# A change to a kernel

A Trainium2 kernel in raw Bass. Each change is traced through the code before it is run; then its result is given, and at the end why.

## The inputs

From the reference program:

~~~python
D_MODEL = 2048
BATCH = 1
SEQ = 256
DEPTH = 1
DEC_BATCH = 8
DEC_SEQ = 4
PAST_LEN = 2048
PAGE_SIZE = 128
N_HEADS = 16
HEAD_DIM = 64
ATTN_WIDTH = N_HEADS * HEAD_DIM
POOL_WIDTH = D_MODEL - ATTN_WIDTH
IN_WIDTH = 3 * ATTN_WIDTH + POOL_WIDTH
POOL_WINDOWS = (2, 4, 8, 16)
N_POOL_GROUPS = len(POOL_WINDOWS)
POOL_GROUP_WIDTH = POOL_WIDTH // N_POOL_GROUPS
POOL_BUF = max(POOL_WINDOWS) - 1
DILATED = ((128, 1), (512, 4), (2048, 16))
MAX_WINDOW = max(w for w, _ in DILATED)
QBLOCK = 128
NUM_BUCKETS = 32
MAX_DISTANCE = MAX_WINDOW
N_GROUPS = 4
EXPERTS_PER_GROUP = 4
N_EXPERTS = N_GROUPS * EXPERTS_PER_GROUP
TOP_K_INNER = 2
D_EXPERT = 512
EPS = 1e-6
SCALE = HEAD_DIM ** -0.5
NEG_INF = -1e30
kernel_name = 'hymba_pool_dilated_hmoe_step'
_drawn_inputs = setup_inputs
def setup_inputs(seed: int = 0) -> dict:
    key = jax.random.key(seed)
    ks = jax.random.split(key, 24)
    win_buf = min(MAX_WINDOW, PAST_LEN)
    nrm = jax.random.normal
    def w(k, shape, fan_in):
        return nrm(k, shape, jnp.float32) * fan_in ** -0.5
    return {
        'x_prompt': nrm(ks[0], (BATCH, SEQ, D_MODEL), jnp.float32),
        'x_sample': nrm(ks[1], (DEC_BATCH, DEC_SEQ, D_MODEL), jnp.float32),
        'cache_k': nrm(ks[2], (DEPTH, DEC_BATCH, win_buf, N_HEADS, HEAD_DIM), jnp.float32),
        'cache_v': nrm(ks[3], (DEPTH, DEC_BATCH, win_buf, N_HEADS, HEAD_DIM), jnp.float32),
        'state_pool': nrm(ks[4], (DEPTH, DEC_BATCH, POOL_BUF, POOL_WIDTH), jnp.float32),
        'rel_bias': 0.5 * nrm(ks[5], (NUM_BUCKETS, N_HEADS), jnp.float32),
        'ln1_w': 1.0 + 0.1 * nrm(ks[6], (DEPTH, D_MODEL), jnp.float32),
        'w_in': w(ks[7], (DEPTH, D_MODEL, IN_WIDTH), D_MODEL),
        'q_norm_w': 1.0 + 0.1 * nrm(ks[8], (DEPTH, HEAD_DIM), jnp.float32),
        'k_norm_w': 1.0 + 0.1 * nrm(ks[9], (DEPTH, HEAD_DIM), jnp.float32),
        'w_pool': w(ks[10], (DEPTH, N_POOL_GROUPS, POOL_GROUP_WIDTH, POOL_GROUP_WIDTH), POOL_GROUP_WIDTH),
        'pool_scale': 1.0 + 0.1 * nrm(ks[11], (DEPTH, POOL_WIDTH), jnp.float32),
        'w_o': w(ks[12], (DEPTH, D_MODEL, D_MODEL), D_MODEL),
        'ln2_w': 1.0 + 0.1 * nrm(ks[13], (DEPTH, D_MODEL), jnp.float32),
        'w_router_group': w(ks[14], (DEPTH, D_MODEL, N_GROUPS), D_MODEL),
        'b_router_group': 0.01 * nrm(ks[15], (DEPTH, N_GROUPS), jnp.float32),
        'w_router_expert': w(ks[16], (DEPTH, D_MODEL, N_EXPERTS), D_MODEL),
        'b_router_expert': 0.01 * nrm(ks[17], (DEPTH, N_EXPERTS), jnp.float32),
        'w_gate': w(ks[18], (DEPTH, N_EXPERTS, D_MODEL, D_EXPERT), D_MODEL),
        'w_up': w(ks[19], (DEPTH, N_EXPERTS, D_MODEL, D_EXPERT), D_MODEL),
        'w_down': w(ks[20], (DEPTH, N_EXPERTS, D_EXPERT, D_MODEL), D_EXPERT),
    }
def setup_inputs(seed=0):
    import zlib
    import numpy as np
    out = dict(_drawn_inputs(seed))
    spreads = {}
    factors = {'q_norm_w': 2.925, 'b_router_group': 64.0, 'b_router_expert': 9.675}
    for name, (base, spread) in spreads.items():
        noise = np.random.default_rng([zlib.crc32(name.encode()), seed]).standard_normal(out[name].shape)
        drawn = base * np.exp(spread * noise) if base else spread * noise
        out[name] = __import__('jax').numpy.asarray(drawn.astype(out[name].dtype))
    for name, factor in factors.items():
        out[name] = (out[name] * factor).astype(out[name].dtype)
    return out
~~~

## The kernel

This version passes the check below. Parts that the changes do not touch are left out, as marked.

~~~python
from contextlib import ExitStack
import math
import numpy as np
import concourse.bass as bass
from concourse import mybir
from concourse.alu_op_type import AluOpType as ALU
F32 = mybir.dt.float32
I32 = mybir.dt.int32
ACT = mybir.ActivationFunctionType
AX = mybir.AxisListType
P = 128
D = 2048
DC = D // P
SEQ, DEC_B, DEC_T, PAST = 256, 8, 4, 2048
NS = DEC_B * DEC_T
TOK = SEQ + NS
CHUNKS = [(0, 128), (128, 128), (256, 32)]
H, HD = 16, 64
# ... lines 19 to 27 left out
EPS = 1e-6
SCALE = HD ** -0.5
# ... lines 30 to 39 left out
KEYS = NEAR + MID + FAR + NS
PASSES = 3
# ... lines 42 to 53 left out
def shape_constants():
# ... lines 55 to 76 left out
    rows, l = np.arange(SEQ)[:, None], np.arange(SEQ)[None]
# ... lines 78 to 92 left out
    eye = np.eye(P, dtype=np.float32)
# ... lines 94 to 99 left out
    for k, (t0, n) in enumerate(CHUNKS):
# ... lines 101 to 105 left out
class Steps:
    def __init__(self, eng, sem):
        self.eng, self.sem, self.n = eng, sem, 0
        self.turn = None
    def did(self, ins):
        ins.then_inc(self.sem, 1)
        self.n += 1
    def settle(self):
        self.eng.wait_ge(self.sem, self.n if self.turn is None else self.turn + self.n)
    def begin(self, turn, per):
        self.outer, self.per = self.n, per
# ... lines 117 to 124 left out
def build(nc, a, o, ctx):
    def sb(name, shape, dt=F32):
        return ctx.enter_context(nc.sbuf_tensor(name, shape, dt))
    def sem(name):
        return ctx.enter_context(nc.semaphore(name))
    ring = sb("ring", [P, SLOTS, SLOT])
    HT = sb("HT", [P, DC * TOK])
    X = sb("X", [P, 3 * D])
# ... lines 133 to 135 left out
    E = sb("E", [64, KEYS - NS + DEC_B * NS])
    Qbd = sb("Qbd", [P, 520])
    qTs = sb("qTs", [P, PAIRS, NS])
    stage = sb("stage", [P, 6, 256])
    sf = sb("sf", [MID, 128])
    stat = sb("stat", [P, 160])
    pidx = sb("pidx", [P, 40], I32)
    gS = sb("gS", [H, 384])
    gates = sb("gates", [P, 80])
    PS = ctx.enter_context(nc.psum_tensor("PS", [P, 8, TILE], F32))
    hT = HT[:, :].rearrange("p (c t) -> p c t", t=TOK)
    x_rows = X[:, :].rearrange("p (c d) -> p c d", d=D)
    z = Z[:, :].rearrange("p (c n) -> p c n", n=IN_W)
    eye, flip = eye2[:, 0:P], eye2[:, P:2 * P]
    ln1T, ln2T = small[:, 0:16], small[:, 16:32]
# ... lines 151 to 154 left out
    relS = small[:, 508:572]
    relP = small[0:33, 572:588]
# ... lines 157 to 159 left out
    KT = X[:, 0:1280].rearrange("p (a n) -> p a n", n=NEAR + NS)
    SB = X[0:64, 1280:1280 + KEYS]
    PTn, PTw = X[:, 1632:1696], X[0:NS, 1696:1760]
# ... lines 163 to 172 left out
    T = ring[:, 4, :].rearrange("p (h n) -> p h n", h=H)
    EC = KEYS - NS + DEC_B * NS
    c_one = ring[0:33, 5, 0:384]
    c_hot = ring[:, 5, 384:384 + EC]
    c_mask = ring[0:64, 5, 384 + EC:384 + 2 * EC]
# ... lines 178 to 184 left out
    GT = gates[:, 0:70].rearrange("p (n v) -> p n v", v=GV)
    GS = [gates[:, 70 + GV * n:70 + GV * (n + 1)] for n in range(2)]
    HTG = [HT[:, n * 2048:(n + 1) * 2048].rearrange("p (c t) -> p c t", t=P) for n in range(2)]
    XG = [X[:, n * D:(n + 1) * D] for n in range(2)]
    HN = Z[:, 0:2048]
    SIL, HID = Z[:, 3200:3712], Z[:, 3712:4224]
    HIDT = Z[:, 4224:4736].rearrange("p (f t) -> p f t", t=P)
    g_scr = nc.dram_tensor("g_scr", (H, 384), F32).ap()
    q_scr = nc.dram_tensor("q_scr", (NS, AW), F32).ap()
# ... lines 194 to 205 stand in the diff
    sT_done, sT_moved = sem("sT_done"), sem("sT_moved")
    d_done, d_moved, y_done, y_moved = sem("d_done"), sem("d_moved"), sem("y_done"), sem("y_moved")
    stage_ready = sem("stage_ready")
    pT, kt_turned, s_done = sem("pT"), sem("kt_turned"), sem("s_done")
    q_stored, near_in, near_v_in, near_v_used = sem("q_stored"), sem("near_in"), sem("near_v_in"), sem("near_v_used")
    mid_done, far_done, sf_turned, pads_ready = sem("mid_done"), sem("far_done"), sem("sf_turned"), sem("pads_ready")
    p_inv = sem("p_inv")
    pS, pPT, pO, sPT, sOT = (sem(n) for n in ("pS", "pPT", "pO", "sPT", "sOT"))
    qk_moved, ktn, p_exp, ppt_moved = (sem(n) for n in ("qk_moved", "ktn", "p_exp", "ppt_moved"))
    s_exp, pts_moved, os_moved, po_moved = (sem(n) for n in ("s_exp", "pts_moved", "os_moved", "po_moved"))
    qbd_ready, p_negmax, p_norm, s_negmax, s_inv, diag = (
        sem(n) for n in ("qbd_ready", "p_negmax", "p_norm", "s_negmax", "s_inv", "diag"))
    wo_done, wo_moved, s_sum = sem("wo_done"), sem("wo_moved"), sem("s_sum")
    rl_done, rl_moved, lgT_done, expd = sem("rl_done"), sem("rl_moved"), sem("lgT_done"), sem("expd")
    exp_in, oh_ready, rank_done, pm_ready, idx_done, idx_ready, gates_ready = (
        sem(n) for n in ("exp_in", "oh_ready", "rank_done", "pm_ready", "idx_done", "idx_ready", "gates_ready"))
    idx_copied, pool_turn, rows_ready = sem("idx_copied"), sem("pool_turn"), sem("rows_ready")
    x1_turned, x1_moved = sem("x1_turned"), sem("x1_moved")
    gathered = [sem(f"gathered{n}") for n in range(2)]
    scattered = [sem(f"scattered{n}") for n in range(2)]
    hn_ready, htg_turned, htg_moved, gs_ready, rms_in = (
        sem(n) for n in ("hn_ready", "htg_turned", "htg_moved", "gs_ready", "rms_in"))
    gate_done, up_done, sil_ready, hid_ready = sem("gate_done"), sem("up_done"), sem("sil_ready"), sem("hid_ready")
    hidT_done, hidT_moved, down_done, out_rows = sem("hidT_done"), sem("hidT_moved"), sem("down_done"), sem("out_rows")
    w_in_t = a["w_in"][0].rearrange("(c p) n -> p c n", p=P)
    w_o_t = a["w_o"][0].rearrange("(c p) n -> p c n", p=P)
    xp_t = a["x_prompt"][0].rearrange("(c p) d -> p c d", p=P)
    xs_t = a["x_sample"].rearrange("b t d -> (b t) d")
    def load_columns(sp, w_t, col, par):
        for half in range(2):
# ... lines 236 to 241 stand in the diff
    BASE_WO = [n + DEC_B for n in BASE_AT]
# ... lines 243 to 250 stand in the diff
        with sp.Fori(1, 4) as i:
            for par in range(2):
                sp.wait_ge(proj_done, 8 * i + (4 * par - 4))
                load_columns(sp, w_in_t, (2 * i + par) * TILE, par)
        sp.wait_ge(bias_moved, 3)
        sp.dma_start(ring[:, 5, 0:1792], a["c_pool"]).then_inc(landed[5], 16)
        sp.dma_start(ring[:, 5, 1792:3840].rearrange("p (g c e) -> p g c e", g=4, c=2),
                     a["w_pool"][0].rearrange("g (c p) e -> p g c e", p=P)).then_inc(state_in, 16)
        sp.wait_ge(h_turned, 12)
        sp.dma_start(state, a["state_pool"][0].rearrange("b r n -> (b r) n")).then_inc(state_in, 16)
        def keys_in(s, i, slot=None):
            slot = s if slot is None else slot
            rows = a["cache_k" if s < 2 else "cache_v"][0, bass.ds(i, 1)]
            if s % 2 == 0:
                sp.dma_start(ring[0:MID, slot, :], rows[:, PAST - 512:PAST - NEAR].rearrange(
                    "a (p j) h d -> p (a j h d)", j=4)).then_inc(landed[slot], 16)
            else:
                sp.dma_start(ring[0:FAR, slot, :].rearrange("p (j n) -> p j n", j=4),
                             rows[:, 0:PAST - 512].rearrange("a (p j) h d -> p (a j) (h d)", j=16)[:, 0:4, :]
# ... lines 270 to 272 left out
        def queries_in(i, slot=5):
            sp.dma_start(ring[0:MID, slot, :].unsqueeze(1), q_scr.rearrange("(b t) n -> b (t n)", t=DEC_T)[
                bass.ds(i, 1), :].unsqueeze(0).to_broadcast([MID, 1, SLOT])).then_inc(landed[slot], 16)
        def turn_loads(i, first=False, last=False):
            def free(which, n):
                sp.wait_ge(h_turned, 12)
# ... lines 279 to 293 left out
            if not last:
                free(far_done, i + 1)
                queries_in(i + 1)
                sp.wait_ge(h_turned, 12)
# ... lines 298 to 315 left out
        for par, frees in enumerate(((mid_done, far_done), (used[2], used[3]))):
# ... lines 317 to 324 left out
        sp.dma_start(z[:, 0:2, 0:D], xp_t).then_inc(x_again, 16)
        sp.dma_start(z[0:NS, 2, 0:D], xs_t).then_inc(x_again, 16)
# ... lines 327 to 357 left out
        sp.wait_ge(idx_ready, 1)
        most = sp.value_load(pidx[0:1, 28:29], min_val=0, max_val=TOK)
        with sp.If(most > P):
            with sp.Fori(1, PASSES) as c:
# ... lines 362 to 364 left out
    def _(pool):
        pool.dma_start(o["pool_sample"][0, :, 0:BUF - DEC_T, :], a["state_pool"][0, :, DEC_T:BUF, :]).then_inc(pstored, 16)
        pool.wait_ge(normed, 2)
        pool.dma_start(q_scr, z[0:NS, 2, 0:AW]).then_inc(q_stored, 16)
        pool.wait_ge(normed, 4)
        for n, name in ((1, "k"), (2, "v")):
            if n == 2:
                pool.wait_ge(z_moved, 3 + 18)
            pool.dma_start(o[f"{name}_prompt"][0, 0].rearrange("(c p) h d -> p c (h d)", p=P),
                           z[:, 0:2, n * AW:(n + 1) * AW]).then_inc(stored, 16)
            pool.dma_start(o[f"{name}_sample"][0].rearrange("b t h d -> (b t) (h d)"),
                           z[0:NS, 2, n * AW:(n + 1) * AW]).then_inc(stored, 16)
        pool.wait_ge(z_moved, 3 + 24)
# ... lines 378 to 381 left out
        with pool.Fori(0, PAIRS) as i:
            pool.wait_ge(pT, i + 1)
            for n, dst in ((0, st_q), (1, st_k), (2, st_v)):
                if n == 2:
                    pool.wait_ge(pO, i + 1)
                pool.tensor_copy(dst, z[:, 0:2, bass.ds(i * P + n * AW, P)]).then_inc(stage_ready, 1)
# ... lines 388 to 396 left out
        def experts(it):
            for n in range(2):
                stage_rows(it * 2 + n, 1, n, it * 4 + (2 * n + 3))
                pool.wait_ge(out_rows, it * 8 + (4 * n + 8))
                if n:
                    pool.wait_ge(scattered[0], it * 16 + 16)
                pool.sem_inc(pool_turn, 1)
# ... lines 404 to 408 left out
                pool.sem_inc(pool_turn, 1)
# ... lines 410 to 417 left out
        pool.wait_ge(idx_ready, 1)
# ... lines 419 to 421 left out
        with pool.If(most > P):
            with pool.Fori(1, PASSES) as c:
                with pool.Fori(0, 2) as j:
                    experts(c * 2 + j)
        for n in range(2):
            pool.wait_ge(gathered[n], 16 * 3)
    @block.scalar
# ... lines 429 to 447 stand in the diff
        act.dma_start(T, bass.AP(g_scr.tensor, 0, [[1, P], [384, H], [1, 256]])).then_inc(landed[4], 16)
        def block_out(i, q, done, turn0):
            act.wait_ge(done, 8 * i + (q + 1))
            act.wait_ge(zT_turned, 8 * i + (8 * turn0 + q + 1))
            act.activation(zTs[:, q % 2, :], PS[:, q % 2, 0:TOK], ACT.Copy).then_inc(zT_moved, 1)
        def z_out(i):
            for q in range(8):
                block_out(i, q, proj_done, 0)
                if q in (4, 7):
                    par = q // 7
                    act.wait_ge(zT_turned, 8 * i + (4 * par + 6))
                    for k, (t0, m) in enumerate(CHUNKS):
                        act.activation(z[0:m, k, bass.ds(i * 2 * TILE + par * TILE, TILE)],
                                       PS[0:m, 2 + k, :], ACT.Copy).then_inc(z_moved, 1)
        def head_roots(w):
            for part in range(2):
# ... lines 464 to 470 stand in the diff
        with act.Fori(2, 3) as i:
            z_out(i)
        head_roots(1)
        with act.Fori(3, 4) as i:
            z_out(i)
        act.wait_ge(sT_done, 1)
        act.activation(qTs[:, :, :], PS[:, 6, 0:256].rearrange("p (a t) -> p a t", t=NS), ACT.Copy,
                       scale=SCALE).then_inc(sT_moved, 1)
        act.activation(KT[:, :, NEAR:NEAR + NS], PS[:, 6, 256:512].rearrange("p (a t) -> p a t", t=NS),
                       ACT.Copy).then_inc(sT_moved, 1)
        for g in range(4):
            for eh in range(2):
                act.wait_ge(y_done, 2 * g + eh + 1)
                act.activation(hT[:, 8 + 2 * g + eh, :], PS[:, 4 + eh, 0:TOK], ACT.Identity,
                               scale=pscale[:, 2 * g + eh:2 * g + eh + 1]).then_inc(y_moved, 1)
        act.wait_ge(diag, 4)
        act.wait_ge(pads_ready, 2)
        with act.Fori(0, PAIRS) as i:
            for g in range(2):
                act.wait_ge(kt_turned, i * 2 + (g + 1))
                act.wait_ge(s_done, i + 1)
                act.activation(KT[:, 4 * g:4 * g + 4, 0:NEAR], PS[:, g, :].rearrange("p (a n) -> p a n", n=NEAR),
                               ACT.Copy).then_inc(ktn, 1)
            act.wait_ge(pT, i + 2)
            for par in range(2):
                r = slice(64 * par, 64 * par + 64)
                act.activation(qTz[par][r], PS[r, 6, 0:256], ACT.Copy, scale=SCALE).then_inc(qk_moved, 1)
            act.activation(kTp, PS[:, 6, 256:512], ACT.Copy).then_inc(qk_moved, 1)
            def prompt_exp(par):
                act.wait_ge(p_negmax, i * 2 + (par + 1))
                for q, (c0, c1) in enumerate(((0, 128), (128, 384))):
                    act.activation(PP[:, par, c0:c1], PS[:, 2 + par, c0:c1], ACT.Exp,
                                   bias=stat[:, 68 + 4 * par + q:69 + 4 * par + q],
                                   accum_out=stat[:, 76 + 4 * par + q:77 + 4 * par + q]).then_inc(p_exp, 1)
            def prompt_turned(par):
                act.wait_ge(pPT, i * 2 + (par + 1))
                act.activation(PPT[:, par, :], PS[:, par, 0:384], ACT.Copy).then_inc(ppt_moved, 1)
            def prompt_scaled(par):
                act.wait_ge(p_inv, i * 2 + (par + 1))
                for q, (c0, c1) in enumerate(((0, 128), (128, 384))):
                    act.activation(PP[:, par, c0:c1], PP[:, par, c0:c1], ACT.Identity,
                                   scale=stat[:, 88 + 2 * par + q:89 + 2 * par + q]).then_inc(p_norm, 1)
            act.wait_ge(s_negmax, i + 1)
            act.activation(SB, SB, ACT.Exp, bias=stat[0:64, 65:66],
                           accum_out=stat[0:64, 66:67]).then_inc(s_exp, 1)
            act.wait_ge(sPT, i + 1)
            act.activation(PTn, PS[:, 5, 0:64], ACT.Copy).then_inc(pts_moved, 1)
            act.activation(PTw, PS[0:NS, 5, 64:128], ACT.Copy).then_inc(pts_moved, 1)
            for n in range(2):
                act.activation(PTb[n].rearrange("p (a n) -> p a n", n=80)[:, :, 0:16],
                               PS[0:MID, 5, 128 + 64 * n:192 + 64 * n].rearrange("p (a n) -> p a n", n=16),
                               ACT.Copy).then_inc(pts_moved, 1)
# ... lines 523 to 530 left out
            for vh in range(2):
                act.activation(OS[:, vh * TILE:(vh + 1) * TILE], PS[0:64, 6 + vh, :], ACT.Identity,
                               scale=stat[0:64, 67:68]).then_inc(os_moved, 1)
            act.wait_ge(pO, i + 2)
            act.activation(hT[:, bass.ds(i, 1), 0:SEQ].rearrange("p a t -> p (a t)"), PS[:, 2, 0:SEQ],
                           ACT.Copy).then_inc(po_moved, 1)
        act.wait_ge(root_in, 7)
        for n in range(4 * 4 + 3):
            if n < 16:
                block_out(n // 8, n % 8, wo_done, 4)
            if n % 4 == 2 and n > 4:
                t = n // 4 - 1
                act.wait_ge(wo_moved, 3 * t + 6)
                for k, (t0, m) in enumerate(CHUNKS):
                    act.activation(z[0:m, k, D + t * TILE:D + (t + 1) * TILE], z[0:m, k, t * TILE:(t + 1) * TILE],
                                   ACT.Square, accum_out=stat[0:m, 96 + 4 * k + t:97 + 4 * k + t]).then_inc(squares, 1)
                act.dma_start(x1_scr[0:SEQ, t * TILE:(t + 1) * TILE].rearrange("(c p) d -> p c d", p=P),
                              z[:, 0:2, t * TILE:(t + 1) * TILE]).then_inc(x1_stored, 16)
                act.dma_start(x1_scr[SEQ:TOK, t * TILE:(t + 1) * TILE],
                              z[0:NS, 2, t * TILE:(t + 1) * TILE]).then_inc(x1_stored, 16)
        act.wait_ge(rl_done, 1)
        act.activation(LG, PS[0:20, 5, 0:TOK], ACT.Copy).then_inc(rl_moved, 1)
        act.wait_ge(root_in, 8)
        act.activation(stat[:, 4:7], stat[:, 4:7], ACT.Sqrt).then_inc(roots, 1)
# ... lines 555 to 558 left out
        def experts(it):
# ... lines 560 to 562 left out
            def turned(k):
                act.wait_ge(hidT_done, it * 8 + (k + 1))
                act.activation(HIDT, PS[:, 2, :].rearrange("p (f t) -> p f t", t=P), ACT.Copy).then_inc(hidT_moved, 1)
# ... lines 566 to 574 left out
        act.wait_ge(idx_ready, 1)
        most = act.value_load(pidx[0:1, 28:29], min_val=0, max_val=TOK)
        with act.If(most > P):
            with act.Fori(1, PASSES) as c:
                with act.Fori(0, 2) as j:
                    experts(c * 2 + j)
    @block.tensor
# ... lines 582 to 598 stand in the diff
        for s in (used[4], used[0], gate_done, up_done, down_done):
# ... lines 600 to 612 stand in the diff
                if q % 4 == 0:
                    pe.wait_ge(moved, 6 * i + (3 * (q // 4) + 3))
                for k, (t0, m) in enumerate(CHUNKS):
                    ins = pe.transpose(PS[0:m, 2 + k, (q % 4) * P:(q % 4 + 1) * P], zTs[:, q % 2, t0:t0 + m], eye)
                ins.then_inc(zT_turned, 1)
            pe.wait_ge(zT_moved, 8 * i + (8 * turn0 + q + 1))
            for half in range(2):
# ... lines 620 to 623 left out
                for c in range(8):
                    cc = half * 8 + c
                    ins = mm(PS[:, q % 2, 0:TOK], w[:, c, (q % 4) * P:(q % 4 + 1) * P], hT[:, cc, :],
# ... lines 627 to 632 left out
        with pe.Fori(0, 4) as i:
            for q in range(8):
                column_block(i, q, proj_done, z_moved, [0] * 4, 0)
        pe.wait_ge(normed, 4)
        for w in range(2):
            for pair in range(PAIRS):
                ins = pe.transpose(PS[:, 6, w * 256 + pair * NS:w * 256 + (pair + 1) * NS],
                                   z[0:NS, 2, w * AW + pair * P:w * AW + (pair + 1) * P], eye[0:NS, 0:NS])
        ins.then_inc(sT_done, 1)
        pe.wait_ge(z_moved, 3 + 24)
        pe.wait_ge(landed[5], 32)
        pe.wait_ge(state_in, 32)
        def windows(g):
            for ch in range(2):
# ... lines 647 to 649 left out
                bank = PS[:, 2 * (g % 2) + ch, :]
                mm(bank[:, 0:256], z[:, 0, u0:u0 + P], c_pool[:, g * 256:(g + 1) * 256], True, False)
                mm(bank[:, 128:256], z[:, 1, u0:u0 + P], c_pool[:, 1024 + g * 128:1152 + g * 128], False, True)
                mm(bank[:, 256:288], state[:, g * GW + ch * P:g * GW + (ch + 1) * P],
                   c_pool[0:DEC_B * BUF, 1536 + g * 32:1568 + g * 32], False, False)
                mm(bank[:, 256:288], z[0:NS, 2, u0:u0 + P],
                   c_pool[0:NS, 1664 + g * 32:1696 + g * 32], False, True).then_inc(d_done, 1)
        def group_map(g):
            pe.wait_ge(d_moved, 2 * g + 2)
            for eh in range(2):
                if g:
                    pe.wait_ge(y_moved, 2 * (g - 1) + eh + 1)
                for ch in range(2):
                    ins = mm(PS[:, 4 + eh, 0:TOK], wpool[:, g, ch, eh * P:(eh + 1) * P], dT[:, g % 2, ch, :],
# ... lines 664 to 674 left out
        with pe.Fori(0, PAIRS) as i:
            pe.wait_ge(const_in, 32)
            pe.wait_ge(mid_done, i + 1)
            pe.wait_ge(near_in, i * 16 + 16)
            for pair in range(PAIRS):
                ins = pe.transpose(PS[:, pair // 4, (pair % 4) * P:(pair % 4 + 1) * P],
                                   near_k[:, pair * P:(pair + 1) * P], eye)
# ... lines 682 to 696 left out
            pe.wait_ge(const_in, 32)
            pe.wait_ge(far_done, i + 1)
            pe.transpose(PS[0:64, 5, MID:MID + FAR], SF[1], eye[0:FAR, 0:FAR]).then_inc(sf_turned, 1)
            pe.wait_ge(qk_moved, i * 3 + 3)
            pe.wait_ge(po_moved, i + 1)
            for par in range(2):
                if par:
                    pe.wait_ge(diag, i * 2 + 4)
                bank = PS[:, 2 + par, :]
# ... lines 706 to 710 left out
                mm(bank[:, 128:384], flip, bias, False, True).then_inc(pS, 1)
            pe.wait_ge(const_in, 32)
# ... lines 713 to 715 left out
            for n in range(2):
                ins = pe.transpose(PS[0:MID, 5, 128 + 64 * n:192 + 64 * n], SB[:, NEAR + n * MID:NEAR + (n + 1) * MID],
                                   eye[0:64, 0:64])
            ins.then_inc(sPT, 1)
            def outputs(probs, values, start=False, stop=False):
                for vh in range(2):
                    ins = mm(PS[0:64, 6 + vh, :], probs, values[:, vh * TILE:(vh + 1) * TILE], start, stop)
                return ins
            pe.wait_ge(pts_moved, i * 4 + 2)
            outputs(PTw, z[0:NS, 2, 2 * AW:3 * AW], start=True)
# ... lines 726 to 736 left out
            for par in range(2):
                pe.wait_ge(p_norm, i * 4 + (2 * par + 2))
                for n in range(3):
                    ins = pe.transpose(PS[:, par, n * P:(n + 1) * P], PP[:, par, n * P:(n + 1) * P], eye)
# ... lines 741 to 743 left out
            for par in range(2):
                pe.wait_ge(ppt_moved, i * 2 + (par + 3))
                out = PS[64 * par:64 * par + 64, 2, :]
                mm(out[:, 0:256], st_v[:, 0, 64 * par:64 * par + 64], PPT[:, par, 0:256], True, False)
                ins = mm(out[:, 128:256], st_v[:, 1, 64 * par:64 * par + 64], PPT[:, par, 256:384], False, True)
            ins.then_inc(pO, 1)
            pe.wait_ge(const_in, 32)
            pe.wait_ge(os_moved, i * 2 + 2)
            for pair in range(PAIRS):
                ins = pe.transpose(PS[:, 3, pair * 64:(pair + 1) * 64], OS[:, pair * P:(pair + 1) * P], eye[0:64, 0:64])
# ... lines 754 to 756 left out
        def x1_block(c):
# ... lines 758 to 760 left out
            for k, (t0, m) in enumerate(CHUNKS):
                ins = pe.transpose(PS[:, 6 + c % 2, t0:t0 + m], z[0:m, k, c * P:(c + 1) * P], eye[0:m, 0:m])
            ins.then_inc(x1_turned, 1)
        def router_block(c):
            pe.wait_ge(x1_moved, c + 1)
            ins = mm(PS[0:20, 5, 0:TOK], wr[:, c, :], x1T[:, c, :], c == 0, c == DC - 1)
# ... lines 767 to 776 left out
        for k, (t0, m) in enumerate(CHUNKS):
            ins = pe.transpose(PS[0:m, 6, k * 20:(k + 1) * 20], LG[:, t0:t0 + m], eye[0:20, 0:20])
        ins.then_inc(lgT_done, 1)
        tri, ones = route[:, 0:P], route[:, P:2 * P]
        oh = [R[:, 72 + 4 * k:76 + 4 * k] for k in range(3)]
        pe.wait_ge(oh_ready, 1)
        for n, parts in enumerate((((tri, 0),), ((ones, 0), (tri, 1)), ((ones, 0), (ones, 1), (tri, 2)),
                                   ((ones, 0), (ones, 1), (ones, 2)))):
# ... lines 785 to 800 stand in the diff
                    s = slot0 + half
                    pe.wait_ge(landed[s], it * 128 + 16 * (BASE_MOE[s] + k + 1))
                    w = ring[:, s, :].rearrange("p (c n) -> p c n", n=TILE)
                    for c in range(8):
                        cc = half * 8 + c
                        ins = mm(PS[:, bank, :], HTG[k // 4][:, cc, :], w[:, c, :], cc == 0, cc == DC - 1)
                    if half == 0:
# ... lines 808 to 817 left out
            def turn_hidden(k):
                pe.wait_ge(hid_ready, it * 8 + (k + 1))
                for f in range(4):
                    ins = pe.transpose(PS[:, 2, f * P:(f + 1) * P], HID[:, f * P:(f + 1) * P], eye)
                ins.then_inc(hidT_done, 1)
            def down(k):
                pe.wait_ge(hidT_moved, it * 8 + (k + 1))
                if k % 4 == 0:
                    pe.wait_ge(out_rows, it * 8 + (k + 4))
                for half in range(2):
                    s = 2 + half
                    pe.wait_ge(landed[s], it * 128 + 16 * (BASE_MOE[s] + k + 1))
                    w = ring[:, s, :].rearrange("p (f n) -> p f n", n=D)
                    for f in range(2):
                        ff = half * 2 + f
                        for q in range(4):
                            ins = mm(PS[:, 3 + q, :], HIDT[:, ff, :], w[:, f, q * TILE:(q + 1) * TILE],
# ... lines 835 to 856 left out
            turn_hidden(7)
            down(7)
        def rows_part(bank, r):
            for q in range(4):
                c = 4 * r + q
                ins = pe.transpose(PS[:, bank, q * P:(q + 1) * P], HN[:, c * P:(c + 1) * P], eye)
            ins.then_inc(htg_turned, 1)
# ... lines 864 to 874 stand in the diff
                with pe.Fori(0, 2) as j:
                    experts(c * 2 + j)
    @block.vector
    def _(dve):
        steps = Steps(dve, dve_step)
        did, settle = steps.did, steps.settle
# ... lines 881 to 912 stand in the diff
                nk = k1 - k0
                v = z[0:m, k0:k1, w * AW:(w + 1) * AW]
                tmp = sq_tmp[0:m, 0:nk * AW]
                v4 = v.rearrange("p c (h d) -> p c h d", d=HD)
                sums = stat[0:m, s0:s0 + nk * H]
                did(dve.tensor_tensor(tmp.rearrange("p (c n) -> p c n", n=AW), v, v, ALU.mult))
                settle()
                did(dve.tensor_reduce(sums, tmp.rearrange("p (s d) -> p s d", d=HD), AX.X, ALU.add))
                settle()
                dve.tensor_scalar(sums, sums, 1.0 / HD, EPS, ALU.mult, ALU.add).then_inc(root_in, 1)
                dve.wait_ge(roots, 2 + 2 * w + part)
                did(dve.reciprocal(sums, sums))
                settle()
                did(dve.tensor_tensor(v4, v4, sums.rearrange("p (c h) -> p c h", h=H).unsqueeze(3).to_broadcast(
                    [m, nk, H, HD]), ALU.mult))
                settle()
                dve.tensor_tensor(v4, v4, qkw[0:m, w, :].unsqueeze(1).unsqueeze(1).to_broadcast([m, nk, H, HD]),
                                  ALU.mult).then_inc(normed, 1)
# ... lines 931 to 935 left out
        def products(slot, half, q_slot=5):
            v = ring[0:MID, slot, half * 2048:(half + 1) * 2048]
            step(dve.tensor_tensor(v, v, ring[0:MID, q_slot, half * 2048:(half + 1) * 2048], ALU.mult))
        def sums(n, j, slot=None):
            slot = n if slot is None else slot
            return dve.tensor_reduce(SF[n][:, 16 * j:16 * j + 16].rearrange("p (a b) -> p b a", a=2),
                                     ring[0:MID, slot, j * AW:(j + 1) * AW].rearrange("p (b a d) -> p b a d", a=2, d=HD),
                                     AX.X, ALU.add)
        def step(ins):
            did(ins)
            settle()
# ... lines 947 to 970 left out
        def turn(i, last=False):
            dve.wait_ge(s_done, i + 2)
            dve.tensor_tensor(SB[:, 0:NEAR], PS[0:64, 4, 0:NEAR], E[:, 0:NEAR], ALU.add).then_inc(s_sum, 1)
            dve.tensor_tensor(SB[:, KEYS - NS:KEYS], PS[0:64, 4, NEAR:NEAR + NS],
                              E[:, bass.ds(i * NS + (KEYS - NS), NS)], ALU.add).then_inc(s_sum, 1)
            dve.wait_ge(sf_turned, i + 1)
            dve.scalar_tensor_tensor(SB[:, NEAR:KEYS - NS], PS[0:64, 5, 0:MID + FAR], SCALE, E[:, NEAR:KEYS - NS],
                                     ALU.mult, ALU.add).then_inc(s_sum, 1)
            dve.wait_ge(s_sum, i * 3 + 3)
            step(dve.tensor_reduce(stat[0:64, 64:65], SB, AX.X, ALU.max))
            dve.tensor_scalar(stat[0:64, 65:66], stat[0:64, 64:65], -1.0, None, ALU.mult).then_inc(s_negmax, 1)
            if not last:
                queries_out(i + 1)
            def prompt_max(par):
# ... lines 985 to 989 left out
                dve.tensor_scalar(stat[:, 68 + 4 * par:70 + 4 * par], stat[:, 84 + 2 * par:86 + 2 * par], -1.0, None,
                                  ALU.mult).then_inc(p_negmax, 1)
# ... lines 992 to 1000 left out
            dve.reciprocal(stat[0:64, 67:68], stat[0:64, 66:67]).then_inc(s_inv, 1)
            for par in range(2):
                dve.wait_ge(p_exp, i * 4 + (2 * par + 2))
                dve.reciprocal(stat[:, 88 + 2 * par:90 + 2 * par], stat[:, 76 + 4 * par:78 + 4 * par]).then_inc(p_inv, 1)
# ... lines 1005 to 1015 left out
            for par in range(2):
# ... lines 1017 to 1019 left out
                dve.tensor_copy(hT[r, 0:PAIRS, bass.ds(i * 4 + SEQ, 4)], blocks).then_inc(diag, 1)
# ... lines 1021 to 1026 left out
        dve.memset(stat[:, 96:108], 1.0).then_inc(root_in, 1)
        for n in range(DC + 5):
            if n in (4, 8, 12, 16):
                t = n // 4 - 1
                dve.wait_ge(zT_turned, 32 + 4 * t + 6)
                for k, (t0, m) in enumerate(CHUNKS):
                    xt = z[0:m, k, t * TILE:(t + 1) * TILE]
                    dve.tensor_tensor(xt, PS[0:m, 2 + k, :], xt, ALU.add).then_inc(wo_moved, 1)
            if n >= 5:
                c = n - 5
                dve.wait_ge(x1_turned, c + 1)
                dve.tensor_scalar(x1T[:, c, :], PS[:, 6 + c % 2, 0:TOK], ln2T[:, c:c + 1], None,
                                  ALU.mult).then_inc(x1_moved, 1)
        dve.wait_ge(squares, 3 + 12)
        did(dve.tensor_reduce(stat[:, 0:3], stat[:, 96:108].rearrange("p (k t) -> p k t", t=4), AX.X, ALU.add))
        settle()
        dve.tensor_scalar(stat[:, 4:7], stat[:, 0:3], 1.0 / D, EPS, ALU.mult, ALU.add).then_inc(root_in, 1)
        dve.wait_ge(route_in, 16)
        step(dve.memset(R, 0.0))
        dve.wait_ge(roots, 6)
        step(dve.reciprocal(stat[:, 8:11], stat[:, 4:7]))
# ... lines 1048 to 1051 left out
        for k, (t0, m) in enumerate(CHUNKS):
            did(dve.scalar_tensor_tensor(L[0:m, k, :], PS[0:m, 6, 20 * k:20 * k + 20], stat[0:m, 8 + k:9 + k],
                                         rb[0:m], ALU.mult, ALU.add))
        settle()
# ... lines 1056 to 1058 left out
        valid = route[:, 5 * P + 3:5 * P + 6].unsqueeze(2)
        tokens = route[:, 5 * P:5 * P + 3].unsqueeze(2)
        order = route[:, 5 * P + 9:5 * P + 13].unsqueeze(1).to_broadcast([P, 3, 4])
        spare = route[:, 5 * P + 6:5 * P + 9]
        def wide(v):
            return v.to_broadcast([P, 3, 4])
        def first_of(dst, src, most):
            step(dve.tensor_tensor(dst, src, wide(most), ALU.is_equal))
            step(dve.tensor_tensor(dst, dst, order, ALU.mult))
            step(dve.tensor_reduce(best, dst, AX.X, ALU.max))
            step(dve.tensor_tensor(dst, dst, wide(best), ALU.is_equal))
        step(dve.tensor_reduce(m1, lg, AX.X, ALU.max))
        first_of(oh, lg, m1)
        dve.tensor_tensor(oh, oh, valid.to_broadcast([P, 3, 4]), ALU.mult).then_inc(oh_ready, 1)
# ... lines 1073 to 1076 left out
        did(dve.tensor_tensor(rh[:, :, 0:4], oh, tokens.to_broadcast([P, 3, 4]), ALU.mult))
        did(dve.tensor_copy(rh[:, :, 4:8], oh))
        dve.wait_ge(rank_done, 1)
        step(dve.tensor_tensor(rank, PS[:, 7, 0:12].rearrange("p (k n) -> p k n", n=4), oh, ALU.mult))
        did(dve.tensor_reduce(R[:, 224:225], PS[:, 7, 12:16], AX.X, ALU.max))
        step(dve.tensor_reduce(pos, rank, AX.X, ALU.add))
        def slots(c):
            for k in range(3):
                dve.tensor_scalar(Pm[:, c, k, :], route[:, (2 + c) * P:(3 + c) * P], R[:, 220 + k:221 + k], None,
                                  ALU.is_equal).then_inc(pm_ready, 1)
        def rows_of(c):
            got, miss = R[:, 184 + 8 * c:192 + 8 * c], R[:, 208 + 4 * c:212 + 4 * c]
            step(dve.tensor_copy(got, PS[:, 6, 64 + 8 * c:72 + 8 * c]))
            step(dve.tensor_scalar(miss, got[:, 4:8], -1.0, 1.0, ALU.mult, ALU.add))
            step(dve.tensor_scalar(miss, miss, spare[:, 0:1], None, ALU.mult))
# ... lines 1092 to 1098 stand in the diff
        rows_of(0)
        step(dve.tensor_tensor(leg, le[:, :, 0:4], wide(oh[:, :, 0:1]), ALU.mult))
        for g in range(1, 4):
            step(dve.tensor_tensor(work, le[:, :, 4 * g:4 * g + 4], wide(oh[:, :, g:g + 1]), ALU.mult))
            step(dve.tensor_tensor(leg, leg, work, ALU.add))
        step(dve.tensor_reduce(m1, leg, AX.X, ALU.max))
        first_of(top, leg, m1)
        step(dve.tensor_scalar(work, top, NEG, None, ALU.mult))
        step(dve.tensor_tensor(leg, leg, work, ALU.add))
        step(dve.tensor_reduce(m2, leg, AX.X, ALU.max))
# ... lines 1109 to 1111 left out
        step(dve.tensor_reduce(m1, expg, AX.X, ALU.add))
        step(dve.tensor_scalar(tmp3, ge, 1.0, None, ALU.add))
        step(dve.tensor_tensor(m1, m1, tmp3, ALU.mult))
        step(dve.reciprocal(m1, m1))
        step(dve.tensor_tensor(m2, m1, ge, ALU.mult))
        step(dve.tensor_tensor(gate4, top, wide(m1), ALU.mult))
        step(dve.tensor_tensor(work, work, wide(m2), ALU.mult))
        step(dve.tensor_tensor(gate4, gate4, work, ALU.add))
        rg = R[:, 232:292].rearrange("p (k g v) -> p k g v", g=NG, v=GV)
        for g in range(NG):
            did(dve.tensor_tensor(rg[:, :, g, 0:4], gate4, wide(oh[:, :, g:g + 1]), ALU.mult))
        dve.tensor_tensor(rg[:, :, :, 4], oh, wide(stat[:, 8:11].unsqueeze(2)), ALU.mult).then_inc(rms_in, 1)
        dve.wait_ge(rms_in, 1)
# ... lines 1125 to 1134 stand in the diff
            scaled_rows(n, it * 2 + (n + 2 * ahead), it * 2 + (n + 2 * ahead + 1))
        def scaled_rows(n, group, nth):
            dve.tensor_copy(GS[n].unsqueeze(1), GT[:, bass.ds(group, 1), :]).then_inc(gs_ready, 1)
            dve.wait_ge(gs_ready, nth)
            dve.tensor_scalar(HN, XG[n], GS[n][:, 4:5], None, ALU.mult).then_inc(hn_ready, 1)
        def quarter_out(n, r, bank):
            dve.tensor_tensor(HTG[n][:, 4 * r:4 * r + 4, :], PS[:, bank, :].rearrange("p (c t) -> p c t", c=4),
                              ln2T[:, 4 * r:4 * r + 4].unsqueeze(2).to_broadcast([P, 4, P]),
                              ALU.mult).then_inc(htg_moved, 1)
        dve.wait_ge(gathered[0], 16)
        scaled_rows(0, 0, 1)
        for r, bank in enumerate(FIRST_BANKS):
# ... lines 1147 to 1156 stand in the diff
            def turned_out(j):
                dve.wait_ge(htg_turned, it * 8 + (j + 5))
                quarter_out(1 - j // 4, j % 4, 7)
            def hidden(k):
                dve.wait_ge(sil_ready, it * 8 + (k + 1))
                dve.wait_ge(up_done, it * 8 + (k + 2))
                if k:
                    dve.wait_ge(hidT_done, it * 8 + k)
                dve.scalar_tensor_tensor(HID, SIL, GS[k // 4][:, k % 4:k % 4 + 1], PS[:, 1, :],
                                         ALU.mult, ALU.mult).then_inc(hid_ready, 1)
            def rows_out(n):
                dve.wait_ge(down_done, it * 8 + (4 * n + 5))
                for q in range(4):
                    v = XG[n][:, q * TILE:(q + 1) * TILE]
                    dve.tensor_tensor(v, PS[:, 3 + q, :], v, ALU.add).then_inc(out_rows, 1)
# ... lines 1172 to 1186 left out
        with dve.If(most > P):
            with dve.Fori(1, PASSES) as c:
                with dve.Fori(0, 2) as j:
                    experts(c * 2 + j)
_OUTS = [("y", (TOK + P, D)), ("k_prompt", (1, 1, SEQ, H, HD)), ("v_prompt", (1, 1, SEQ, H, HD)),
         ("pool_prompt", (1, 1, BUF, PW)), ("k_sample", (1, DEC_B, DEC_T, H, HD)),
         ("v_sample", (1, DEC_B, DEC_T, H, HD)), ("pool_sample", (1, DEC_B, BUF, PW))]
# ... lines 1194 to 1232 left out
~~~

## The check

Each version is built for the chip and then run in the instruction-level simulator with its race detector on. The run must end, and the outputs must be finite and agree with the reference within bounds. A version can fail by a data race, a semaphore race, a deadlock, NaN or inf, wrong values, a read of memory that it has not written, or a refusal by the build. The simulator fills memory that was never written with NaN and refuses most reads of bytes that still belong to an earlier tile.

## Change 1, to the kernel above

~~~diff
--- before.py
+++ after.py
@@ -194,12 +194,14 @@
     x1_scr = nc.dram_tensor("x1_scr", (TOK, D), F32).ap()
     landed = [sem(f"landed{s}") for s in range(SLOTS)]
     used = [sem(f"used{s}") for s in range(SLOTS)]
-    x_in, const_in, state_in = sem("x_in"), sem("const_in"), sem("state_in")
+    x_in = [sem(f"x_in{k}") for k in range(3)]
+    const_in, state_in = sem("const_in"), sem("state_in")
     g_stored, x_again, route_in, x1_stored = sem("g_stored"), sem("x_again"), sem("route_in"), sem("x1_stored")
     stored, pstored = sem("stored"), sem("pstored")
     dve_step, act_step = sem("dve_step"), sem("act_step")
     squares, root_in, roots = sem("squares"), sem("root_in"), sem("roots")
-    h_rows, h_turned, h_moved = sem("h_rows"), sem("h_turned"), sem("h_moved")
+    h_turned, h_moved = sem("h_turned"), sem("h_moved")
+    rms_ready, h_rows = sem("rms_ready"), [sem(f"h_rows{k}") for k in range(3)]
     bias_mm, bias_moved, g_ready = sem("bias_mm"), sem("bias_moved"), sem("g_ready")
     proj_done, z_moved, zT_moved, zT_turned = (sem(n) for n in ("proj_done", "z_moved", "zT_moved", "zT_turned"))
     normed = sem("normed")
@@ -236,6 +238,7 @@
             s = 2 * par + half
             sp.dma_start(ring[:, s, :].rearrange("p (c n) -> p c n", n=TILE),
                          w_t[:, half * 8:half * 8 + 8, bass.ds(col, TILE)]).then_inc(landed[s], 16)
+    TURN_BANKS = (6, 7, 0, 1)
     FIRST_BANKS = (7, 0, 1, 2)
     block = ctx.enter_context(nc.Block())
     BASE_AT = [4, 4, 5, 4]
@@ -243,8 +246,9 @@
     BASE_MOE = [n + 2 for n in BASE_WO] + [1, 2 + DEC_B - 1]
     @block.sync
     def _(sp):
-        sp.dma_start(x_rows[:, 0:2, :], xp_t).then_inc(x_in, 16)
-        sp.dma_start(x_rows[0:NS, 2, :], xs_t).then_inc(x_in, 16)
+        for k in range(2):
+            sp.dma_start(x_rows[:, k, :], xp_t[:, k, :]).then_inc(x_in[k], 16)
+        sp.dma_start(x_rows[0:NS, 2, :], xs_t).then_inc(x_in[2], 16)
         sp.dma_start(ring[:, 5, 0:384 + 2 * EC], a["c_bias"]).then_inc(landed[5], 16)
         for par in range(2):
             load_columns(sp, w_in_t, par * TILE, par)
@@ -429,19 +433,21 @@
     def _(act):
         act.dma_start(eye2[:, :], a["c_eye"]).then_inc(const_in, 16)
         act.dma_start(small[:, 0:588], a["small"]).then_inc(const_in, 16)
-        act.sem_inc(z_moved, 3)
         act.sem_inc(zT_moved, 2)
         act.sem_inc(zT_turned, 2)
         act.sem_inc(ppt_moved, 2)
         act.sem_inc(po_moved, 1)
         act.wait_ge(root_in, 1)
-        act.wait_ge(x_in, 32)
         for k, (t0, m) in enumerate(CHUNKS):
+            act.wait_ge(x_in[k], 16)
             act.activation(Z[0:m, k * D:(k + 1) * D], x_rows[0:m, k, 0:D], ACT.Square,
                            accum_out=stat[0:m, k:k + 1]).then_inc(squares, 1)
         act.wait_ge(root_in, 2)
         act.activation(stat[:, 4:7], stat[:, 4:7], ACT.Sqrt).then_inc(roots, 1)
-        act.wait_ge(bias_moved, 1)
+        act.wait_ge(rms_ready, 1)
+        act.activation(x_rows[:, 1, :], x_rows[:, 1, :], ACT.Identity, scale=stat[:, 9:10]).then_inc(h_rows[1], 1)
+        act.wait_ge(bias_mm, 1)
+        act.activation(gS[:, :], PS[0:H, 5, 0:384], ACT.Copy).then_inc(g_ready, 1)
         act.wait_ge(g_ready, 1)
         act.dma_start(g_scr, gS[:, :]).then_inc(g_stored, 16)
         act.wait_ge(g_stored, 16)
@@ -464,7 +470,8 @@
                 act.wait_ge(root_in, 3 + 2 * w + part)
                 v = stat[:, 16:48] if part == 0 else stat[0:NS, 48:64]
                 act.activation(v, v, ACT.Sqrt).then_inc(roots, 1)
-        act.wait_ge(roots, 1)
+        act.wait_ge(bias_moved, 3)
+        act.sem_inc(z_moved, 3)
         with act.Fori(0, 2) as i:
             z_out(i)
         head_roots(0)
@@ -582,17 +589,6 @@
     def _(pe):
         def mm(out, lhsT, rhs, start, stop):
             return pe.matmul(out, lhsT, rhs, start=start, stop=stop, skip_group_check=True)
-        def turn_rows(rows, moved0):
-            for n in range(12):
-                k, g = n // 4, n % 4
-                m = CHUNKS[k][1]
-                if n >= 2:
-                    pe.wait_ge(h_moved, moved0 + n - 1)
-                for q in range(4):
-                    c = 4 * g + q
-                    ins = pe.transpose(PS[:, 6 + n % 2, q * m:(q + 1) * m], rows[0:m, k, c * P:(c + 1) * P],
-                                       eye[0:m, 0:m])
-                ins.then_inc(h_turned, 1)
         pe.sem_inc(pT, 1)
         pe.sem_inc(pO, 1)
         pe.sem_inc(s_done, 1)
@@ -600,13 +596,22 @@
             pe.sem_inc(s, 1)
         pe.wait_ge(const_in, 32)
         pe.wait_ge(landed[5], 16)
-        mm(PS[0:H, 0, 0:384], relP, c_one, True, True).then_inc(bias_mm, 1)
+        mm(PS[0:H, 5, 0:384], relP, c_one, True, True).then_inc(bias_mm, 1)
         for n, (c0, c1) in enumerate(((0, 320), (320, EC))):
-            mm(PS[0:64, 1 + n, 0:c1 - c0], relS, c_hot[:, c0:c1], True, True).then_inc(bias_mm, 1)
-        pe.wait_ge(h_rows, 3)
-        turn_rows(x_rows, 0)
+            mm(PS[0:64, 3 + n, 0:c1 - c0], relS, c_hot[:, c0:c1], True, True).then_inc(bias_mm, 1)
+        for n in range(12):
+            k, g = n // 4, n % 4
+            m = CHUNKS[k][1]
+            if g == 0:
+                pe.wait_ge(h_rows[k], 1)
+            if n >= 4:
+                pe.wait_ge(h_moved, n - 3)
+            for q in range(4):
+                c = 4 * g + q
+                ins = pe.transpose(PS[:, TURN_BANKS[n % 4], q * m:(q + 1) * m], x_rows[0:m, k, c * P:(c + 1) * P],
+                                   eye[0:m, 0:m])
+            ins.then_inc(h_turned, 1)
         pe.wait_ge(h_moved, 12)
-        pe.wait_ge(bias_moved, 3)
         def column_block(i, q, done, moved, base, turn0):
             def turn_block(q):
                 pe.wait_ge(zT_moved, 8 * i + (8 * turn0 + q + 3))
@@ -785,16 +790,13 @@
             for q, (m, k) in enumerate(parts):
                 ins = mm(PS[:, 7, 4 * n:4 * n + 4], m, oh[k], q == 0, q == len(parts) - 1)
         ins.then_inc(rank_done, 1)
-        def pass_tables(c):
-            for what, (sem_in, n_in, col0, n_col) in enumerate(((pm_ready, 3 * c + 3, 160, 8),
-                                                                (gates_ready, 1, 232, 20))):
-                pe.wait_ge(sem_in, n_in)
-                bank = 6 if what == 0 else 5
+        for bank, sem_in, per, col0, n_col in ((6, pm_ready, 3, 160, 8), (5, gates_ready, 0, 232, 20)):
+            for c in range(PASSES):
+                pe.wait_ge(sem_in, per * c + max(per, 1))
                 for k in range(3):
                     ins = mm(PS[:, bank, 64 + n_col * c:64 + n_col * (c + 1)], Pm[:, c, k, :],
                              R[:, col0 + n_col * k:col0 + n_col * (k + 1)], k == 0, k == 2)
                 ins.then_inc(idx_done, 1)
-        pass_tables(0)
         def experts(it):
             def up(k, bank, slot0, done):
                 for half in range(2):
@@ -864,11 +866,9 @@
         pe.wait_ge(hn_ready, 1)
         for r, bank in enumerate(FIRST_BANKS):
             rows_part(bank, r)
-        for c in range(1, PASSES):
-            pass_tables(c)
-        pe.wait_ge(idx_ready, 1)
         with pe.Fori(0, 2) as it:
             experts(it)
+        pe.wait_ge(idx_ready, 1)
         most = pe.value_load(pidx[0:1, 28:29], min_val=0, max_val=TOK)
         with pe.If(most > P):
             with pe.Fori(1, PASSES) as c:
@@ -881,32 +881,27 @@
         dve.sem_inc(diag, 2)
         dve.sem_inc(wo_moved, 3)
         dve.memset(stat[:, 0:3], 1.0).then_inc(root_in, 1)
-        def rms_rows(src, dst, n):
-            dve.wait_ge(squares, 3 * n)
-            dve.tensor_scalar(stat[:, 4:7], stat[:, 0:3], 1.0 / D, EPS, ALU.mult, ALU.add).then_inc(root_in, 1)
-            dve.wait_ge(roots, 1 if n == 1 else 6)
-            did(dve.reciprocal(stat[:, 8:11], stat[:, 4:7]))
-            settle()
-            for k, (t0, m) in enumerate(CHUNKS):
-                dve.tensor_scalar(dst[0:m, k, 0:D], src[0:m, k, 0:D], stat[0:m, 8 + k:9 + k], None,
-                                  ALU.mult).then_inc(h_rows, 1)
-        def columns_out(gain, turned0):
-            for n in range(12):
-                k, g = n // 4, n % 4
-                t0, m = CHUNKS[k]
-                dve.wait_ge(h_turned, turned0 + n + 1)
-                dve.tensor_tensor(hT[:, 4 * g:4 * g + 4, t0:t0 + m],
-                                  PS[:, 6 + n % 2, 0:4 * m].rearrange("p (c t) -> p c t", c=4),
-                                  gain[:, 4 * g:4 * g + 4].unsqueeze(2).to_broadcast([P, 4, m]),
-                                  ALU.mult).then_inc(h_moved, 1)
-        rms_rows(x_rows, x_rows, 1)
+        dve.wait_ge(squares, 3)
+        dve.tensor_scalar(stat[:, 4:7], stat[:, 0:3], 1.0 / D, EPS, ALU.mult, ALU.add).then_inc(root_in, 1)
+        dve.wait_ge(roots, 1)
+        dve.reciprocal(stat[:, 8:11], stat[:, 4:7]).then_inc(rms_ready, 1)
+        dve.wait_ge(rms_ready, 1)
+        for k in (0, 2):
+            m = CHUNKS[k][1]
+            dve.tensor_scalar(x_rows[0:m, k, :], x_rows[0:m, k, :], stat[0:m, 8 + k:9 + k], None,
+                              ALU.mult).then_inc(h_rows[k], 1)
+        for n in range(12):
+            k, g = n // 4, n % 4
+            t0, m = CHUNKS[k]
+            dve.wait_ge(h_turned, n + 1)
+            dve.tensor_tensor(hT[:, 4 * g:4 * g + 4, t0:t0 + m],
+                              PS[:, TURN_BANKS[n % 4], 0:4 * m].rearrange("p (c t) -> p c t", c=4),
+                              ln1T[:, 4 * g:4 * g + 4].unsqueeze(2).to_broadcast([P, 4, m]),
+                              ALU.mult).then_inc(h_moved, 1)
         dve.wait_ge(bias_mm, 3)
-        dve.tensor_copy(gS[:, :], PS[0:H, 0, 0:384]).then_inc(g_ready, 1)
-        dve.wait_ge(g_ready, 1)
         for n, (c0, c1) in enumerate(((0, 320), (320, EC))):
-            dve.tensor_tensor(E[:, c0:c1], PS[0:64, 1 + n, 0:c1 - c0], c_mask[:, c0:c1], ALU.add).then_inc(bias_moved, 1)
+            dve.tensor_tensor(E[:, c0:c1], PS[0:64, 3 + n, 0:c1 - c0], c_mask[:, c0:c1], ALU.add).then_inc(bias_moved, 1)
         dve.memset(Qbd[:, :], 0.0).then_inc(bias_moved, 1)
-        columns_out(ln1T, 0)
         for w in range(2):
             dve.wait_ge(z_moved, 9 + 6 * w)
             for part, (m, k0, k1, s0) in enumerate(((P, 0, 2, 16), (NS, 2, 3, 48))):
@@ -1092,7 +1087,8 @@
             step(dve.tensor_tensor(miss, miss, got[:, 0:4], ALU.add))
             step(dve.tensor_copy(pidx[:, 14 + 4 * c:18 + 4 * c], miss))
             dve.tensor_copy(pidx[:, 4 * c:4 * c + 4], got[:, 0:4]).then_inc(rows_ready, 1)
-        slots(0)
+        for c in range(PASSES):
+            slots(c)
         step(dve.memset(pidx[:, 12:14], 0))
         step(dve.memset(GT, 0.0))
         dve.wait_ge(idx_done, 1)
@@ -1125,10 +1121,9 @@
         settle()
         dve.memset(stat[:, 110:111], 0.0).then_inc(gates_ready, 1)
         def gates_of(c):
-            dve.wait_ge(idx_done, 2 * c + 2)
+            dve.wait_ge(idx_done, PASSES + c + 1)
             step(dve.tensor_copy(gates[:, 20 * c:20 * c + 20], PS[:, 5, 64 + 20 * c:84 + 20 * c]))
         gates_of(0)
-        dve.sem_inc(out_rows, 4)
         def rows_in(it, n, ahead):
             dve.wait_ge(gathered[n], it * 16 + 16 * (ahead + 1))
             dve.wait_ge(htg_turned, it * 8 + 4 * (n + 2 * ahead))
@@ -1147,10 +1142,10 @@
             dve.wait_ge(htg_turned, r + 1)
             quarter_out(0, r, bank)
         for c in range(1, PASSES):
-            slots(c)
-            dve.wait_ge(idx_done, 2 * c + 1)
+            dve.wait_ge(idx_done, c + 1)
             rows_of(c)
             gates_of(c)
+        dve.sem_inc(out_rows, 4)
         dve.tensor_copy(pidx[:, 28:29], R[:, 224:225]).then_inc(idx_ready, 1)
         dve.wait_ge(idx_ready, 1)
         def experts(it):
~~~

### Trace

1. The hunks in order.
 - `x_in` becomes three semaphores, `h_rows` three, and `rms_ready` is new.
 - `TURN_BANKS = (6, 7, 0, 1)`.
 - sync: X arrives by three DMAs, one semaphore each.
 - scalar: `sem_inc(z_moved, 3)` moves to just before the first `z_out` loop, behind `bias_moved >= 3`; each Square waits its own `x_in[k]`; ScalarE scales chunk 1 and copies bank 5 to `gS`; `wait_ge(roots, 1)` goes.
 - tensor: bias matmuls go to banks 5, 3, 4; transposes rotate over four banks; the `bias_moved` wait goes; route tables run as one double loop; the `idx_ready` wait goes behind the first expert loop.
 - vector: inlined norm, chunks 0 and 2 only; turn-outs before the E adds; `slots` for all passes early; `idx_done` numbers renumbered; `sem_inc(out_rows, 4)` moved later.

2. X loads. `x_rows[:, k, :]` with `xp_t[:, k, :]` is [128, 2048] on both sides; the sample part fills rows 0:32 of chunk 2. Squares wait 16 on each semaphore, one DMA apiece. Writer and reader match.

3. The norm. DVE memsets stat 0:3 and increments root_in to 1; ACT waits that. Three Squares give squares 3; DVE writes 4:7, root_in 2; ACT Sqrt, roots 1; DVE reciprocal, rms_ready 1. ACT then scales chunk 1 from `stat[:, 9:10]`. Is Square's read of chunk 0 finished before DVE scales in place? squares 3 covers all three. Does ACT's in-place write of chunk 1 follow its own Square read? The chain squares, roots, rms_ready orders it through DVE. Chunk 2 uses rows 0:32. stat columns 9:10 = 8+1. Correct.

4. Row signals. h_rows[0] and [2] come from DVE, h_rows[1] from ACT, each one increment. PE waits `h_rows[k] >= 1` at n = 0, 4, 8. Each semaphore has one writer.

5. Turn banks. n=0..3 write banks 6, 7, 0, 1. n=4 writes bank 6 after h_moved 1, which is the copy of n=0. n=11 waits 8, the copy of n=7, the bank-1 user. DVE reads bank `TURN_BANKS[n % 4]` after h_turned n+1. 4*m is at most 512 columns, one bank. Bias banks 3, 4, 5 are disjoint from 6, 7, 0, 1. h_turned totals 12 as before, so the sync waits `h_turned, 12` hold.

6. Bias. Bank 5 rows 0:16 are written by the first mm. ACT waits bias_mm 1: increments are in PE order, so one means the first matmul, and the other two cannot come sooner. ACT reads bank 5 while PE writes banks 3 and 4: different banks. `relP`, `c_one` come under const_in 32 and landed[5] 16. gS is stored after `wait_ge(g_ready, 1)`. T is loaded to ring slot 4 with `landed[4]`, unchanged. `c_mask` is in slot 5; sync overwrites slot 5 after `bias_moved, 3`, which DVE still raises after both adds. `c_one` and `c_hot` reads precede bias_mm 3, which DVE waited. Bias count: two adds plus the Qbd memset, three.

7. Do the E adds now racing with the projection matter? PE no longer waits bias_moved before column blocks. Column blocks write PS banks q%2 (0, 1), and zT transposes write banks 2+k: 2, 3, 4. Banks 3 and 4 hold the bias until DVE reads them. What guards the transposes? In turn_block `if q % 4 == 0: pe.wait_ge(moved, 6 * i + (3 * (q // 4) + 3))`: for i=0, q=0 that is z_moved 3. Those three now come only from ACT's `sem_inc(z_moved, 3)`, after `bias_moved, 3`. So bank 3 and 4 writes come after the DVE reads. Banks 0 and 1: `h_moved, 12` means DVE finished them. bank 5 was read by ACT before g_ready, and ACT is in program order before the z_moved increment.

8. Deadlock through that move. ACT's path before: g_stored, then the T DMA, then bias_moved 3. bias_moved comes from DVE after h_moved 12, which needs PE transposes, which need h_rows[1] from ACT, issued earlier on ACT. PE block 0: proj_done can precede z_moved; PE stalls at the first transpose only. ACT then reaches z_out. No cycle. Is z_moved incremented by a sequencer instruction while ACT's own later activations also increment it? The increment of 3 is issued first, and z_out's activations wait for zT_turned, which needs PE past z_moved 3. Waits on z_moved elsewhere (9, 15, 21, 27) are reached only with the later ones. Does ACT writing Z chunks race with Square's scratch in Z? z_out writes Z from ACT itself; the Square outputs were seen complete through squares 3 and the root chain. The removed `roots, 1` wait: rms_ready covers it, since DVE waited roots 1.

9. X and h. KT and SB live in X; their first writes come long after h_turned. `Z` first z write waits on PE. Qbd memset on DVE order unchanged in effect; its readers follow later.
 The removed `rms_rows` ended with `did`; dve_step now loses one count. `Steps.did` counts in Python, so `n` and the semaphore stay aligned, both one lower. `settle` uses n, and the added reciprocal's own increment goes to rms_ready.

10. Route tables. DVE issues `slots(0..2)`: pm_ready 3, 6, 9, all Pm[:, c] distinct. PE: bank 6 for c=0,1,2 with pm_ready 3, 6, 9, writing columns 64+8c; then bank 5 with gates_ready `max(0,1)` = 1. idx_done 1, 2, 3 for indices and 4, 5, 6 for gates. DVE: rows_of(0) waits 1; gates_of(c) waits PASSES+c+1 = 4, 5, 6; rows_of(c) waits c+1 = 2, 3. The numbers fit.
 Bank collision: after idx_done 1, DVE's `rows_of(0)` reads bank 6, columns 64:72, by `step(dve.tensor_copy(got, PS[:, 6, 64 + 8 * c:72 + 8 * c]))`. PE at that moment may run the c=1 matmuls into bank 6, columns 72:80, after pm_ready 6. pm_ready 6 and 9 were raised before DVE reached its idx_done wait. Nothing makes PE wait for DVE between c=0 and c=1. Before the change, PE's next matmul after c=0 in bank 6 waited on gates_ready, and the c=1 table came after rows_part. Now it does not.

11. Is it closed by order? DVE runs the pidx memset and the GT memset between slots and the wait, with settles. PE's nine small matmuls need only pm_ready, so PE may finish all three before DVE arrives, in practice; but no semaphore says so. The idx_done wait is 1, and DVE could read bank 6 while PE writes it in the same 32-partition quadrants. The Trainium skill's PSUM page says a TensorE write against a VectorE read of the same bank and quadrant collides even at disjoint columns. Is the same true of gates_of(0), waiting 4, against PE's c=1 and c=2 gates matmuls into bank 5? Here gates_ready 1 frees all three at once, and DVE waits 4 while PE writes columns 84:104 and 104:124 for 5 and 6. DVE's `tensor_copy(gates[:, 0:20], PS[:, 5, 64:84])` follows immediately on 4. That overlap is near certain in time: the DVE read starts while PE still has six matmuls to run in bank 5.

12. Earlier passing order for that pair: `pass_tables(0)` ended with the gates table and PE next waited hn_ready, which DVE raises after gates_of(0). So the old code had the guard, and the new loop drops it.

13. Remaining places. `first_mm` of c=1 clears bank 6's bits only, not data, so column 64:72 values survive. out_rows 4 moves after gates_of(2) and before idx_ready; PE's down(0) waits out_rows 4, so banks 5 and 6 are not overwritten by down products before gates_of(2). Up products use other banks (1 is named in `hidden`); FIRST_BANKS 7, 0, 1, 2 avoid 5 and 6. PE's idx_ready now follows the loop and still precedes its value_load. Pool's wait on out_rows is for larger counts (8). These close.

14. Weighing. Setup, turn and bias hunks close on their semaphores. What stays is PE writing PSUM bank 5 (c=1, 2) and bank 6 while DVE reads another column range of the same bank, with only idx_done 4 or 1 between. It is unordered whatever the columns, and for bank 5 the timing makes it likely to meet in the run. No deadlock or count fault is met earlier. Whether the detector judges by bank or by bytes decides; the bank conflict is the forecast.

Verdict before the run: it fails with a data race (chance of passing: 30 in 100).

### Result

The version failed with a data race.

~~~text
PsumBankConflict: PSUM bank conflict (core 0): DVE READ(PS) and the earlier PE WRITE(PS) both use PSUM bank 6, partitions 0-31, and nothing orders them: the earlier instruction is PE instruction #1688 and engine DVE is only synchronized with PE instructions through #1682.
Prior Instruction I-2501 :  PE Matmult out=[dt.float32@PS_set+3152:[[4096, 128], [1, 8]]] in=[dt.float32@X_set+5440:[[6144, 128], [1, 8]], dt.float32@Z_set+3072:[[12288, 128], [1, 128]]] start_tensor_calc=False stop_tensor_calc=True tile_size=(128, 128) tile_position=(0, 0)  update:S[idx_done]++1
Current Instruction I-4192 : DVE TensorCopy wait:S[idx_done]>=1 out=[dt.float32@X_set+5448:[[6144, 128], [1, 8]]] in=[dt.float32@PS_set+3136:[[4096, 128], [1, 8]]]  update:S[dve_step]++1
~~~

## Trying a fix

Steps 10 and 11 found this: `rows_of(0)`, released by `idx_done` 1, reads PS+3136; PE #1688, the c=2 index matmul, writes PS+3152, also bank 6. DVE must wait for each bank's last table; `gates_of` has the same slip in bank 5 and is mended too.

~~~diff
--- before.py
+++ after.py
@@ -1092,5 +1092,5 @@
         step(dve.memset(pidx[:, 12:14], 0))
         step(dve.memset(GT, 0.0))
-        dve.wait_ge(idx_done, 1)
+        dve.wait_ge(idx_done, PASSES)
         rows_of(0)
         step(dve.tensor_tensor(leg, le[:, :, 0:4], wide(oh[:, :, 0:1]), ALU.mult))
@@ -1122,5 +1122,5 @@
         dve.memset(stat[:, 110:111], 0.0).then_inc(gates_ready, 1)
         def gates_of(c):
-            dve.wait_ge(idx_done, PASSES + c + 1)
+            dve.wait_ge(idx_done, 2 * PASSES)
             step(dve.tensor_copy(gates[:, 20 * c:20 * c + 20], PS[:, 5, 64 + 20 * c:84 + 20 * c]))
         gates_of(0)
~~~

`idx_done` 3 follows the last index table in bank 6 and 6 the last gates table in bank 5, so every DVE read comes after the writes. PE needs only `pm_ready` 9 for the first three and `gates_ready` 1 for the rest, both raised before the waits they release, so no cycle appears. Later products into banks 5 and 6 wait for `out_rows` 4. The remaining risk is a fault in the expert part that this one hid. Chance of passing: 88 in 100.

The patched version passed the check.

The run confirms the cure: DVE reads bank 6 only after the third index table; the patched version was not run on a chip. No run tested the bank 5 wait alone. "DVE must wait" is too strong: PE could wait, or the passes could use different banks. Given up is the overlap of the pass 0 reads with the later tables. The `dve.wait_ge(idx_done, c + 1)` left in the loop is now redundant.

## Why change 1 failed

The deciding rule is on the Trainium skill's PSUM page, and the message applies it: a TensorE write and a VectorE read in one bank and quadrant collide even at disjoint columns.

In the passing kernel PE wrote the c=1 tables only after `hn_ready`, which DVE raises after `rows_of(0)` and `gates_of(0)`; the c=2 index table needed `pm_ready` 9, raised after pass 1 was read.

On a chip. A chip would be harmed whenever the two overlap in time.

The trace in hindsight. Step 10 decided it, and step 12 named the lost guard.

Step 9 is false where it says the removed `rms_rows` "ended with `did`": its `did` was the reciprocal, followed by `settle()` and the `h_rows` scalings. The count of one lost `dve_step` increment stands.

The result settles step 14's doubt: the detector judges by bank, since the columns it names are disjoint. Bank 6 was reported first, although steps 11 and 14 thought bank 5 the likelier meeting.

Step 11's second pair, the bank 5 gate tables, has the same missing order and was not reached by the failing run; the patched version orders it by a wait for all six tables. Step 13's "Up products use other banks" rested partly on left-out lines.

To carry over. When producer matmuls that were issued one pass at a time are batched, check that the consumer's read of an early pass is ordered against PE's later writes to the same PSUM bank and quadrant, even where the columns are disjoint.
